# A change to a kernel

A Trainium2 kernel in raw Bass. Each change is traced through the code before it is run; then its result is given, and at the end why.

## The inputs

From the reference program:

~~~python
D_MODEL = 1024
BATCH = 1
SEQ = 512
DEPTH = 2
N_EVEN = (DEPTH + 1) // 2
N_ODD = DEPTH // 2
D_FF = 2816
MIX_WIDTH = D_MODEL
HALF = MIX_WIDTH // 2
CONV_WIDTH = 4
RG_WIDTH = HALF
RG_BLOCKS = 8
RG_BLK = RG_WIDTH // RG_BLOCKS
RG_C = 8.0
ML_HEADS = 4
ML_DH = HALF // ML_HEADS
ML_CHUNK = 64
ML_NORM_EPS = 1e-6
RK_WIDTH = HALF
RK_HEADS = 8
RK_DH = RK_WIDTH // RK_HEADS
RK_DECAY_LORA = 32
RK_A_LORA = 32
RK_G_LORA = 64
RK_NORM_EPS = 64e-5
GLA_HEADS = 4
GLA_DK = 64
GLA_DV = HALF // GLA_HEADS
GLA_GATE_LORA = 16
GLA_TAU = 16.0
GLA_CHUNK = 64
GLA_NORM_EPS = 1e-5
DEEPNORM_ALPHA = (2.0 * DEPTH) ** 0.25
DEEPNORM_BETA = (8.0 * DEPTH) ** -0.25
LN_EPS = 1e-5
EVEN_SIZES = (RG_WIDTH, RG_WIDTH, 2 * HALF, HALF, HALF, 2 * ML_HEADS)
EVEN_IN = sum(EVEN_SIZES)
RK_SIZES = (RK_WIDTH, RK_WIDTH, RK_WIDTH, RK_DECAY_LORA, RK_A_LORA, RK_G_LORA)
RK_IN = sum(RK_SIZES)
GLA_SIZES = (GLA_HEADS * GLA_DK, GLA_HEADS * GLA_DK, HALF, GLA_GATE_LORA, HALF)
GRID_W = 64
NA_KH = 8
def setup_inputs(seed=0):
    out = dict(first_inputs(seed))
    for name, value in second_inputs(seed + 1).items():
        if name != "x":
            out[name + "_2"] = value
    return out
def setup_inputs(seed=0):
    import zlib
    import numpy as np
    out = dict(_drawn_inputs(seed))
    spreads = {}
    factors = {'mem_norm_g_2': 2.716}
    for name, (base, spread) in spreads.items():
        noise = np.random.default_rng([zlib.crc32(name.encode()), seed]).standard_normal(out[name].shape)
        drawn = base * np.exp(spread * noise) if base else spread * noise
        out[name] = __import__('jax').numpy.asarray(drawn.astype(out[name].dtype))
    for name, factor in factors.items():
        out[name] = (out[name] * factor).astype(out[name].dtype)
    return out
~~~

## The kernel

This version passes the check below. Parts that the changes do not touch are left out, as marked.

~~~python
from contextlib import ExitStack, nullcontext
import numpy as np
import concourse.bass as bass
from concourse import mybir
from dataclasses import dataclass
F32 = mybir.dt.float32
F32R = mybir.dt.float32r
ALU = mybir.AluOpType
ACT = mybir.ActivationFunctionType
AX_X = mybir.AxisListType.X
P = 128
S = 512
# ... lines 13 to 35 left out
    def __init__(self, sem, base=PRIME):
        self.sem, self.base = sem, base
    def at(self, n):
        return self.base + n
# ... lines 40 to 62 left out
    at = 0
# ... lines 64 to 114 left out
    at, out = 0, {}
# ... lines 116 to 124 left out
        at = start[name]
# ... lines 126 to 155 left out
    def wait(self, n=None):
# ... lines 157 to 177 left out
def program(nc, t):
# ... lines 179 to 182 left out
    with ctx:
# ... lines 184 to 196 left out
        cols = sb("cols", [P, n_cols])
# ... lines 198 to 202 left out
        bank = [ctx.enter_context(nc.psum_tensor(f"bank{b}", [P, S], F32)) for b in range(8)]
# ... lines 204 to 229 left out
        qk_ready, vt_ready, vt_psum, rows_ready, frame_ready, u_ready = (
            signal(n) for n in ("qk_ready", "vt_ready", "vt_psum", "rows_ready", "frame_ready", "u_ready"))
        score_ready, weight_arg, weight_ready, floor_ready, masked = (
            signal(n) for n in ("score_ready", "weight_arg", "weight_ready", "floor_ready", "masked"))
        attended, h_ready, y_ready, pair_ready = (signal(n) for n in ("attended", "h_ready", "y_ready", "pair_ready"))
# ... lines 235 to 263 left out
        def for_chunks(eng, n, body, unroll=2, peel=2):
            turns = max(0, (n - peel) // unroll)
# ... lines 266 to 269 left out
            else:
                turns = 0
# ... lines 272 to 284 left out
        def linear(pe, out, s, at, kts, hi, lo, first=True, last=True, group=True):
            wh, wl = (w_hi[:, s, :], w_lo[:, s, :]) if isinstance(s, int) else s
            for n, k in enumerate(kts):
# ... lines 288 to 290 left out
                mm = pe.matmul(out, wl[:, w], hi(k), start=False, stop=last and n == len(kts) - 1,
                               skip_group_check=not group)
# ... lines 293 to 298 left out
        with nc.Block() as block:
            @block.sync
            def _(sp):
# ... lines 302 to 310 left out
                sp.dma_start(cols[:, :], t["cols"]).then_inc(loads_done, 16)
# ... lines 312 to 469 left out
        def centre_vector(dve, n, scale, b, before=BEFORE, shift=SHIFT):
# ... lines 471 to 509 left out
        def half_stats(pe, nb, t):
# ... lines 511 to 514 left out
            pe.matmul(b[:, HS:S], const["mean_d"], nb.sq[:, 1, halves[t]], start=False, stop=True,
                      skip_group_check=True).then_inc(half_means[nb.p].sem, 1)
# ... lines 517 to 842 left out
        def even_mixer(l):
            n0 = c_next[0]
            c_next[0] = n0 + EVEN_TILES // 2
            with ExitStack() as scope:
# ... lines 847 to 849 left out
                def at(kb, *shape, rows=P):
                    n = int(np.prod(shape))
                    ap = arena[0:rows, kb * 256:kb * 256 + n]
                    return ap.rearrange("p (a b) -> p a b", b=shape[-1])
                U = at(0, 4, S)
                QK = at(16, 8, S)
                O = at(40, 4, S)
                VT = at(48, S // P, S)
# ... lines 858 to 861 left out
        def even_project(n0, at, U, QK, O, VT, fr, rate, ucol):
# ... lines 863 to 871 left out
            with stage_block(True) as block:
# ... lines 873 to 878 left out
                def _(pe):
# ... lines 880 to 899 left out
                    def turn_u():
                        pe.wait_ge(frame_ready.sem, frame_ready.at(1))
# ... lines 902 to 916 left out
                def _(act):
# ... lines 918 to 933 left out
                    for j in range(n):
                        if j > 1:
                            split(j // 2, j % 2)
                        if j == 0:
                            lam = cols[:, col_at["rg_lambda"]:col_at["rg_lambda"] + 4]
# ... lines 939 to 975 left out
                        elif j == QKK + 1:
                            act.wait_ge(centred.sem, centred.at(1))
                            act.wait_ge(gates_ready.sem, gates_ready.at(16))
                            for st in range(NS):
                                act.wait_ge(vt_psum.sem, vt_psum.at(st + 1))
                                act.activation(VT[:, st, :], bank[4 + st][:, :], ACT.Copy).then_inc(vt_ready.sem, 1)
# ... lines 982 to 998 left out
                def _(dve):
# ... lines 1000 to 1028 left out
                    for j in range(n):
# ... lines 1030 to 1033 left out
                        if j == 1:
                            lam = cols[:, col_at["rg_lambda"]:col_at["rg_lambda"] + 4]
# ... lines 1036 to 1043 left out
                        elif j == RGG:
# ... lines 1045 to 1052 left out
                            dve.tensor_tensor(fr[:, 2, :], rows[:, 0, :], fr[:, 1, :], ALU.subtract).then_inc(frame_ready.sem, 1)
                            dve.wait_ge(frame_ready.sem, frame_ready.at(1))
# ... lines 1055 to 1081 left out
            end_stage(bank_free0=7, bank_free1=6, psum_ready=4, act_chain=4, decay_ready=1, gates_ready=16, inflow_ready=1,
                      y_ready=4, u_ready=4, qk_ready=8, rows_ready=1, frame_ready=1, centred=1, vt_psum=NS + 1, vt_ready=NS,
                      dve_chain=6 * 8 + 3 + 6 + 4 + 8 + 4 * 3, **lead_counts())
        def mlstm(at, U, QK, O, VT, fr, ucol):
            H4, ST = 4, S // P
            scale = float(P) ** -0.5
            W = [at(56 + 8 * m, ST, S) for m in range(2)]
# ... lines 1089 to 1091 left out
            def span(st):
                return slice(st * P, S)
            def score_at(st):
                return bank[min(st, 2)][:, span(st)] if st < 3 else bank[2][:, 0:P]
            with stage_block() as block:
                @block.tensor
                def _(pe):
# ... lines 1099 to 1104 left out
                    def scores(h):
                        pe.wait_ge(inflow_ready.sem, inflow_ready.at(ST * h))
                        for st in range(ST):
                            mm = pe.matmul(score_at(st), QK[:, 4 + h, st * P:(st + 1) * P], QK[:, h, span(st)],
                                           start=True, stop=True)
                        mm.then_inc(score_ready.sem, 1)
                    def sums(h):
                        pe.wait_ge(h_ready.sem, h_ready.at(h))
                        for st in range(ST):
                            pe.wait_ge(masked.sem, masked.at(ST * h + st + 1))
                            pe.matmul(bank[4][:, span(st)], VT[:, st, h * P:(h + 1) * P], W[h % 2][:, st, span(st)],
                                      start=st == 0, stop=st == ST - 1)
                            mm = pe.matmul(bank[5][:, span(st)], const["ones"], W[h % 2][:, st, span(st)],
                                           start=st == 0, stop=st == ST - 1)
                        mm.then_inc(attended.sem, 1)
                    def mean(h):
                        pe.wait_ge(h_ready.sem, h_ready.at(h + 1))
# ... lines 1122 to 1127 left out
                    scores(0)
                    for h in range(H4 + 1):
# ... lines 1130 to 1137 left out
                        if h + 1 < H4:
                            scores(h + 1)
                @block.scalar
                def _(act):
                    def weights(h):
                        act.wait_ge(psum_ready.sem, psum_ready.at(h + 1))
                        act.wait_ge(h_ready.sem, h_ready.at(h - 1))
                        act.activation(EM[:, h % 2, :], bank[7][:, :], ACT.Exp, scale=-1.0).then_inc(floor_ready.sem, 1)
                        act.wait_ge(weight_arg.sem, weight_arg.at(h + 1))
                        for st in range(ST):
# ... lines 1148 to 1185 left out
                def _(dve):
                    ch = Chain(dve, dve_chain)
                    def weight_args(h):
                        dve.wait_ge(psum_ready.sem, psum_ready.at(h + 1))
                        dve.wait_ge(attended.sem, attended.at(h - 1))
                        for st in range(ST):
# ... lines 1192 to 1194 left out
                    def weigh(h):
                        dve.wait_ge(score_ready.sem, score_ready.at(h + 1))
                        dve.wait_ge(weight_ready.sem, weight_ready.at(h + 1))
                        for st in range(ST):
# ... lines 1199 to 1209 left out
                    def divide(h):
                        dve.wait_ge(decay_ready.sem, decay_ready.at(2 * h + 2))
                        dve.wait_ge(rest_ready.sem, rest_ready.at(h - 1))
                        dve.tensor_tensor(H[:, h % 2, :], bank[4][:, :], EM[:, h % 2, :], ALU.mult).then_inc(h_ready.sem, 1)
# ... lines 1214 to 1239 left out
                def _(pool):
                    for h in range(H4 + 1):
                        if h < H4:
                            for st in range(ST):
                                pool.wait_ge(inflow_ready.sem, inflow_ready.at(ST * h + st + 1))
                                d = W[h % 2][:, st, st * P:(st + 1) * P]
                                pool.affine_select(out=d, in_=d, pattern=[[1, P]], compare_op=ALU.is_ge, fill=0.0,
                                                   base=0, channel_multiplier=-1).then_inc(masked.sem, 1)
# ... lines 1248 to 1253 left out
            end_stage(psum_ready=H4, score_ready=H4, weight_arg=H4, weight_ready=H4, inflow_ready=ST * H4, floor_ready=H4,
                      masked=ST * H4, attended=H4, gates_ready=H4, decay_ready=2 * H4, h_ready=H4, mean_ready=H4, centred=H4,
# ... lines 1256 to 1262 left out
                def at(kb, *shape, rows=P):
                    n = int(np.prod(shape))
                    ap = arena[0:rows, int(kb * 256):int(kb * 256) + n]
                    return ap if len(shape) == 1 else ap.rearrange("p (a b) -> p a b", b=shape[1])
# ... lines 1267 to 1274 left out
        def gla(n0, at, RK, one_less, OG, GO, lora, scan_reset):
            n = ODD_TILES // 2
            C, NB, H4 = 64, S // P, 4
            NC = S // C
# ... lines 1279 to 1284 left out
            VT = at(72, NB, S)
            K2T = at(80, 2, S)
            ST = at(84, NC + 1, 2 * P)
# ... lines 1288 to 1294 left out
            with stage_block(True) as block:
# ... lines 1296 to 1306 left out
                def _(pe):
# ... lines 1308 to 1326 left out
                    def turn_k():
                        pe.wait_ge(decay_ready.sem, decay_ready.at(3))
                        pe.wait_ge(vt_ready.sem, vt_ready.at(NB))
                        for b in range(NB):
# ... lines 1331 to 1335 left out
                    def scores(bb):
                        if bb:
                            pe.wait_ge(masked.sem, masked.at(1))
                        for b in (2 * bb, 2 * bb + 1):
                            for h in range(H4):
                                f, k, tok = slice(64 * (h % 2), 64 * (h % 2) + 64), h // 2, slice(b * P, (b + 1) * P)
                                to = 256 * (b % 2) + P * k
                                mm = pe.matmul(bank[6 + h % 2][:, to:to + P], GK[f, k, tok], GQ[f, k, tok],
                                               start=True, stop=True)
                        mm.then_inc(score_ready.sem, 1)
                    def key_values(bb):
                        pe.wait_ge(vt_ready.sem, vt_ready.at(NB + 2))
                        if bb:
                            pe.wait_ge(masked.sem, masked.at(2))
                        for b in (2 * bb, 2 * bb + 1):
                            for c in range(2):
                                tok = slice(C * c, C * c + C)
                                for h in range(H4):
                                    f, k = slice(64 * (h % 2), 64 * (h % 2) + 64), h // 2
                                    src = 256 * (b % 2) + P * k + 64 * (h % 2)
                                    to = 256 * (b % 2) + P * k
                                    mm = pe.matmul(bank[4 + 2 * bb + c][f, to:to + P], K2T[tok, b // 2, src:src + 64],
                                                   VT[tok, b, h * P:(h + 1) * P], start=True, stop=True)
                        mm.then_inc(qk_ready.sem, 1)
                    def two_heads(k):
                        pe.wait_ge(masked.sem, masked.at(2))
                        pe.wait_ge(state_ready.sem, state_ready.at(2 * NC))
                        for h in (2 * k, 2 * k + 1):
                            for b in range(NB):
                                pe.matmul(bank[4 + h][:, b * P:(b + 1) * P], VT[:, b, h * P:(h + 1) * P],
                                          AT[:, b, h * P:(h + 1) * P], start=b == 0, stop=False, skip_group_check=True)
                        for c in range(NC):
                            for r in range(2):
                                f, tok = slice(64 * r, 64 * r + 64), slice(c * C, (c + 1) * C)
                                mm = pe.matmul(bank[4 + 2 * k + r][:, tok], ST[f, c, k * P:(k + 1) * P], GQ[f, k, tok],
                                               start=False, stop=c % 2 == 1, skip_group_check=True)
# ... lines 1372 to 1377 left out
                    for j in range(6, n + 1):
# ... lines 1379 to 1385 left out
                        elif j == 9:
                            turn_k()
                            scores(0)
                        elif j == 10:
                            scores(1)
# ... lines 1391 to 1399 left out
                def _(act):
# ... lines 1401 to 1414 left out
                    def copy_v(b):
                        act.wait_ge(vt_psum.sem, vt_psum.at(b + 1))
                        act.activation(VT[:, b, :], bank[(6, 7, 4, 5)[b]][:, :], ACT.Copy).then_inc(vt_ready.sem, 1)
# ... lines 1418 to 1421 left out
                    for j in range(n):
# ... lines 1423 to 1442 left out
                        elif j == 7:
                            act.wait_ge(frame_ready.sem, frame_ready.at(1))
                            act.activation(E1[:, :, :], CUM[:, :, :], ACT.Exp, scale=tau).then_inc(gates_ready.sem, 1)
                            act.activation(E2[:, :, :], CUM[:, :, :], ACT.Exp, scale=-tau).then_inc(gates_ready.sem, 1)
                            act.activation(dec[:, :, :], CUM[:, :, C - 1::C], ACT.Exp, scale=tau)
                            act.wait_ge(frame_ready.sem, frame_ready.at(2))
                            act.activation(K2[:, :, :], Z[:, :, :], ACT.Exp, scale=tau).then_inc(gates_ready.sem, 1)
                        elif j == 8:
                            for m in range(2):
                                act.wait_ge(vt_psum.sem, vt_psum.at(NB + m + 1))
# ... lines 1453 to 1459 left out
                def _(dve):
                    ch = Chain(dve, dve_chain)
                    split = ahead(split_lo, dve, n0, n, 1)
                    mu = cols[:, col_at["rk_mu"]:col_at["rk_mu"] + 13]
                    ka = cols[:, col_at["rk_k_a"]:col_at["rk_k_a"] + 4]
# ... lines 1465 to 1481 left out
                    def mask_scores(bb):
                        m = mask[:, :].bitcast(mybir.dt.uint32).unsqueeze(1).broadcast_to([P, 2, P])
                        dve.wait_ge(score_ready.sem, score_ready.at(bb + 1))
                        for b in (2 * bb, 2 * bb + 1):
                            for r in range(2):
                                src = bank[6 + r][:, 256 * (b % 2):256 * (b % 2) + 256]
                                ins = dve.copy_predicated(AT[:, b, :].rearrange("p (k r s) -> p k r s", k=2, r=2)[:, :, r, :],
                                                          m, src.rearrange("p (k s) -> p k s", k=2))
                        ins.then_inc(masked.sem, 1)
                    def states(bb):
                        dve.wait_ge(qk_ready.sem, qk_ready.at(bb + 1))
                        for c in range(4 * bb, 4 * bb + 4):
                            if c:
                                dve.wait_ge(state_ready.sem, state_ready.at(2 * c))
                            for k in range(2):
                                src = 256 * (c // 2 % 2) + P * k
                                dve.scalar_tensor_tensor(
                                    out=ST[:, c + 1, k * P:(k + 1) * P], in0=ST[:, c, k * P:(k + 1) * P],
                                    scalar=dec[:, k, c:c + 1], in1=bank[4 + 2 * bb + c % 2][:, src:src + P],
                                    op0=ALU.mult, op1=ALU.add).then_inc(state_ready.sem, 1)
                    for j in range(n):
# ... lines 1503 to 1506 left out
                        if j == 5:
# ... lines 1508 to 1514 left out
                            ins.then_inc(frame_ready.sem, 1)
                            dve.wait_ge(frame_ready.sem, frame_ready.at(1))
                            for k in range(2):
                                cum = CUM[:, k, :].rearrange("p (c s) -> p c s", s=C)
                                ins = dve.tensor_tensor(Z[:, k, :].rearrange("p (c s) -> p c s", s=C),
                                                        cum[:, :, C - 1:C].broadcast_to([P, NC, C]), cum, ALU.subtract)
                            ins.then_inc(frame_ready.sem, 1)
                        elif j == 7:
# ... lines 1523 to 1529 left out
                            dve.wait_ge(vt_psum.sem, vt_psum.at(NB))
                            ch.add(dve.memset(AT[:, :, :], 0.0))
                            ch.add(dve.memset(ST[:, 0, :], 0.0))
                            ch.wait()
                        elif j == 8:
                            mask_scores(0)
                        elif j == 9:
                            mask_scores(1)
# ... lines 1538 to 1544 left out
            end_stage(bank_free0=7, bank_free1=6, product_ready=1, psum_ready=1, vt_psum=NB + 2, decay_ready=3,
                      vt_ready=NB + 2, score_ready=2, qk_ready=2, masked=2, state_ready=2 * NC, attended=H4, act_chain=2,
                      gates_ready=5, frame_ready=2, dve_chain=2 + 13 + 3, **lead_counts())
        def rwkv(at, RK, one_less, OG, GO, lora, reset):
            C, NB, H8 = 32, S // P, 8
            NC = S // C
# ... lines 1551 to 1554 left out
            TT = at(50, C, 32)
            last = at(54, 4, NC)
            masks = at(54.25, 2 * P + C)
            strict, incl, low = masks[:, 0:P], masks[:, P:2 * P], masks[:, 2 * P:2 * P + C]
            rwkv_features(at, RK, one_less, KD, BI, BV, last, masks, kappa, lora, reset)
            rwkv_solve(at, KD, BI, TT, low, OG, GO)
            rwkv_chunks(at, RK, KD, BI, TT, last, strict, incl)
            rwkv_output(at, RK, KD, BV, lora)
        def rwkv_features(at, RK, one_less, KD, BI, BV, last, masks, kappa, lora, reset):
            C = 32
# ... lines 1565 to 1569 left out
            with stage_block() as block:
# ... lines 1571 to 1576 left out
                def _(pe):
                    def low_rank(k):
                        w = slice(k * P, (k + 1) * P)
# ... lines 1580 to 1604 left out
                def _(act):
# ... lines 1606 to 1611 left out
                    def decays(k):
                        cum, cp = CUM[:, k, :], CP[:, k, :]
                        act.wait_ge(frame_ready.sem, frame_ready.at(k + 1))
                        act.wait_ge(r_scaled.sem, r_scaled.at(k - 1))
                        ch.add(act.activation(CE[:, k % 2, :], cum, ACT.Exp, scale=-kappa))
                        ch.add(act.activation(last[:, k, :], cum[:, C - 1::C], ACT.Exp, scale=-kappa))
# ... lines 1618 to 1636 left out
                def _(dve):
                    ch = Chain(dve, dve_chain)
                    def early(k):
# ... lines 1640 to 1649 left out
                        dve.tensor_tensor(CP[:, k, :], CUM[:, k, :], LW[:, k, :], ALU.subtract).then_inc(frame_ready.sem, 1)
# ... lines 1651 to 1659 left out
                    def keys(k):
# ... lines 1661 to 1664 left out
                        dve.tensor_tensor(BI[:, k, :], KD[:, k, :], A[:, k, :], ALU.mult).then_inc(h_ready.sem, 1)
                    def factors(k):
# ... lines 1667 to 1670 left out
                        dve.wait_ge(h_ready.sem, h_ready.at(k + 1))
# ... lines 1672 to 1685 left out
            end_stage(rows_ready=1, gates_ready=4, psum_ready=4, square_ready=4, square_used=4, product_ready=4,
                      attended=4, h_ready=4, scale_ready=8, scaled=4, frame_ready=4, decay_ready=4, r_scaled=4, rest_ready=4, dve_chain=4 * 5, act_chain=4 * 2)
        def rwkv_solve(at, KD, BI, TT, low, OG, GO):
            C, NB, H8 = 32, S // P, 8
            LT = at(72, 32, C)
            LS = at(76, C, C)
            T = at(80, C, C)
            prod = at(84, C * C)
            sq, rs = at(88, 2, S), at(92, 2, S)
            H4 = 4
            with stage_block() as block:
                @block.tensor
                def _(pe):
# ... lines 1699 to 1707 left out
                    for b in range(NB):
                        tok = slice(b * P, (b + 1) * P)
                        pe.wait_ge(masked.sem, masked.at(2 * b - 2))
                        for k in range(4):
                            for r in range(2):
                                f = slice(64 * r, 64 * r + 64)
                                mm = pe.matmul(bank[2 * (b % 2) + r][:, k * P:(k + 1) * P], KD[f, k, tok], BI[f, k, tok],
                                               start=True, stop=True)
                                if k == 3:
                                    mm.then_inc(score_ready.sem, 1)
# ... lines 1718 to 1721 left out
                    pe.wait_ge(masked.sem, masked.at(2 * NB))
                    warm(pe, 0, 27)
                @block.scalar
                def _(act):
# ... lines 1726 to 1737 left out
                    def gain(h):
                        act.wait_ge(y_ready.sem, y_ready.at(h + 1))
                        act.activation(OG[:, h, :], OG[:, h, :], ACT.Copy, scale=col("gla_norm_g", h)).then_inc(h_ready.sem, 1)
                        act.wait_ge(h_ready.sem, h_ready.at(h + 1))
# ... lines 1742 to 1761 left out
                def _(dve):
# ... lines 1763 to 1765 left out
                    ch.add(dve.memset(T[:, :, :].rearrange("p s t -> p (s t)")[:, 0::C + 1], 1.0))
                    for g in range(2 * NB):
                        dve.wait_ge(score_ready.sem, score_ready.at(g + 1))
                        for c in range(4):
                            p = slice(C * c, C * c + C)
                            src = bank[g % 4][p, :].rearrange("p (h s) -> p h s", h=4)[:, :, C * c:C * c + C]
                            ins = dve.tensor_tensor(LT[p, 4 * g:4 * g + 4, :], src,
                                                    low[p, :].unsqueeze(1).broadcast_to([C, 4, C]), ALU.mult)
                        ins.then_inc(masked.sem, 1)
                    dve.wait_ge(masked.sem, masked.at(2 * NB))
                    ch.add(dve.transpose(LS[:, :, :], LT[:, :, :].rearrange("p h s -> p s h")))
                    ch.wait()
                    for i in range(C - 1):
                        rest = C - 1 - i
                        pr = prod[:, 0:(i + 1) * rest].rearrange("p (j s) -> p j s", s=rest)
                        ch.add(dve.tensor_tensor(pr, T[:, 0:i + 1, i:i + 1].broadcast_to([P, i + 1, rest]),
                                                 LS[:, i:i + 1, i + 1:C].broadcast_to([P, i + 1, rest]), ALU.mult))
                        ch.wait()
                        ch.add(dve.tensor_tensor(T[:, 0:i + 1, i + 1:C], T[:, 0:i + 1, i + 1:C], pr, ALU.subtract))
                        ch.wait()
                    dve.transpose(TT[:, :, :], T[:, :, :].rearrange("p s t -> p t s"))
            end_stage(masked=2 * NB, score_ready=2 * NB, dve_chain=3 + 2 * (C - 1), mean_ready=H4, centred=H4,
                      square_ready=H4, square_used=H4, scale_ready=2 * H4, y_ready=H4, h_ready=H4, rounded=H4, rest_ready=H4)
        def rwkv_chunks(at, RK, KD, BI, TT, last, strict, incl):
            C, NB, H8 = 32, S // P, 8
            ident = const["identity"]
            M, A1, A2, BD = (at(56 + 4 * n, H8, P) for n in range(4))
            KDT, VT, BT, KT2, U, U1, SA = (at(72 + 2 * n, S) for n in range(7))
            B2, K2, W1 = (at(86 + 2 * n, 4, P) for n in range(3))
            ST = at(92, 5, 4 * 64)
            DS = at(97, 4 * 64)
# ... lines 1797 to 1816 stand in the diff
                        if 1 <= x <= 2:
                            pe.wait_ge(decay_ready.sem, decay_ready.at(2 * b + x))
                        pe.wait_ge(vt_ready.sem, vt_ready.at(4 * b + x - 1))
# ... lines 1820 to 1830 stand in the diff
                        scores(b, 1)
                        pe.wait_ge(state_ready.sem, state_ready.at(4 * b + 1))
                        scores(b, 2)
                        pe.wait_ge(masked.sem, masked.at(3 * b + 1))
                        pe.wait_ge(vt_ready.sem, vt_ready.at(4 * b + 4))
                        for h in TURNS:
                            mm = pe.matmul(bank[0][:, cells(h)], M[:, h, :], VT[:, cells(h)], start=True, stop=True)
                        mm.then_inc(attended.sem, 1)
                        pe.wait_ge(frame_ready.sem, frame_ready.at(b + 1))
                        for h in TURNS:
                            f, k = heads(h)
                            mm = pe.matmul(bank[1][f, k * P:(k + 1) * P], KDT[:, cells(h)], BD[:, h, :],
                                           start=True, stop=True)
                        mm.then_inc(attended.sem, 1)
                        pe.wait_ge(masked.sem, masked.at(3 * b + 2))
                        pe.wait_ge(u_ready.sem, u_ready.at(3 * b + 1))
                        for h in TURNS:
                            mm = pe.matmul(bank[2][:, cells(h)], BD[:, h, :], U[:, cells(h)], start=True, stop=True)
                        mm.then_inc(attended.sem, 1)
                        pe.wait_ge(u_ready.sem, u_ready.at(3 * b + 3))
                        pe.wait_ge(masked.sem, masked.at(3 * b + 3))
                    def steps(b):
                        for c in range(4):
                            g = 4 * b + c
                            p = slice(C * c, C * c + C)
                            pe.wait_ge(state_ready.sem, state_ready.at(g + 1))
                            for h in TURNS:
                                f, k = heads(h)
                                mm = pe.matmul(bank[3 - 3 * (h // 4)][p, k * 64:k * 64 + 64], W1[f, k, p],
                                               ST[f, g % 5, k * 64:k * 64 + 64], start=True, stop=True)
                            mm.then_inc(qk_ready.sem, 1)
                            for h in TURNS:
                                f, k = heads(h)
                                pe.matmul(bank[4][f, k * 64:k * 64 + 64], KT2[p, cells(h)], VT[p, cells(h)], start=k == 0,
                                          stop=False, skip_group_check=True)
                            pe.wait_ge(h_ready.sem, h_ready.at(g + 1))
                            for h in TURNS:
                                f, k = heads(h)
# ... lines 1869 to 1897 stand in the diff
                    def turned(b, x):
                        out, bk = ((KDT, 6), (BT, 7), (KT2, 6), (VT, 7))[x]
                        act.wait_ge(vt_psum.sem, vt_psum.at(4 * b + x + 1))
                        act.activation(out[:, :], bank[bk][:, :], ACT.Copy).then_inc(vt_ready.sem, 1)
                    def leave(b):
                        for r, bk in ((0, 5), (1, 2)):
                            f = slice(64 * r, 64 * r + 64)
                            ins = act.activation(KD[f, :, b * P:(b + 1) * P],
                                                 bank[bk][f, :].rearrange("p (k t) -> p k t", k=4), ACT.Copy)
                        ins.then_inc(y_ready.sem, 1)
                    for b in range(NB):
                        for x in range(3 if b else 4):
                            turned(b, x)
                        if b:
# ... lines 1912 to 1920 left out
                    act.wait_ge(pair_ready.sem, pair_ready.at(NB))
                    leave(NB - 1)
                @block.gpsimd
                def _(pool):
                    pool.memset(BD[:, :, :], 0.0).then_inc(pool_zero.sem, 1)
                    def ends(b):
                        tok = slice(b * P, (b + 1) * P)
                        if b:
                            pool.wait_ge(vt_psum.sem, vt_psum.at(4 * b - 1))
                        for out, src, off in ((B2, BI, 0), (K2, RK, 4)):
                            for k in range(4):
                                o = out[:, k, :].rearrange("p (c s) -> p c s", s=C)
                                i = src[:, off + k, tok].rearrange("p (c s) -> p c s", s=C)
                                e = last[:, k, 4 * b:4 * b + 4].unsqueeze(2).broadcast_to([P, 4, C])
# ... lines 1935 to 1937 left out
                    for b in range(NB):
                        if b + 1 < NB:
                            ends(b + 1)
                        for c in range(4):
                            g = 4 * b + c
                            pool.wait_ge(state_ready.sem, state_ready.at(g + 1))
                            e = last[:, :, g:g + 1].broadcast_to([P, 4, 64])
                            pool.tensor_tensor(DS[:, :].rearrange("p (k i) -> p k i", k=4),
                                               ST[:, g % 5, :].rearrange("p (k i) -> p k i", k=4), e, ALU.mult)\
                                .then_inc(rest_ready.sem, 1)
                @block.vector
                def _(dve):
                    dve.memset(ST[:, 0, :], 0.0).then_inc(state_ready.sem, 1)
                    dve.wait_ge(pool_zero.sem, pool_zero.at(1))
                    def mask_scores(b, x):
                        out, m = ((M, strict), (A1, incl), (A2, incl))[x]
# ... lines 1954 to 1969 stand in the diff
                        mask_scores(b, 2)
                        dve.wait_ge(u_ready.sem, u_ready.at(3 * b + 3))
                        for c in range(4):
                            g = 4 * b + c
                            p = slice(C * c, C * c + C)
                            dve.wait_ge(qk_ready.sem, qk_ready.at(g + 1))
                            for r in range(2):
                                out, u1 = (a[p, :].rearrange("p (k r i) -> p k r i", k=4, r=2)[:, :, r, :] for a in (SA, U1))
                                ins = dve.scalar_tensor_tensor(
                                    out=out, in0=bank[3 - 3 * r][p, 0:256].rearrange("p (k i) -> p k i", k=4),
                                    scalar=-1.0, in1=u1, op0=ALU.mult, op1=ALU.subtract)
                            ins.then_inc(h_ready.sem, 1)
                            dve.wait_ge(psum_ready.sem, psum_ready.at(g + 1))
# ... lines 1983 to 1988 stand in the diff
                      rest_ready=4 * NB)
        def rwkv_output(at, RK, Y, BV, lora):
            sq, rs = at(56, 4, S), at(64, 4, S)
            with stage_block() as block:
                @block.tensor
                def _(pe):
                    for k in range(4):
                        pe.matmul(bank[4 + k][:, :], const["half_mean"], Y[:, k, :], start=True, stop=True)\
                            .then_inc(mean_ready.sem, 1)
                    for k in range(4):
                        pe.matmul(bank[k][:, :], lora[64:P, k * P:(k + 1) * P], RK[64:P, 12, :], start=True, stop=True)\
                            .then_inc(gates_ready.sem, 1)
                        pe.wait_ge(square_ready.sem, square_ready.at(k + 1))
                        pe.matmul(bank[4 + k][:, :], const["half_mean"], sq[:, k, :], start=True, stop=True)\
# ... lines 2003 to 2102 left out
        def finish_scalar(act, work, n, b, after=0):
# ... lines 2104 to 2107 left out
        def finish_pool(pool, work, after=0):
# ... lines 2109 to 2113 left out
        def finish_tensor(pe, work, after=0):
# ... lines 2115 to 2121 left out
        M = 256
# ... lines 2123 to 2255 left out
        def attend(l, Q, KM, VM, o_hi, o_lo, work, factor):
# ... lines 2257 to 2286 left out
            with ExitStack() as scope:
# ... lines 2288 to 2302 left out
                half = [slice(64 * r, 64 * r + 64) for r in range(2)]
# ... lines 2304 to 2318 left out
                with stage_block() as block:
                    @block.sync
                    def _(sp):
                        def load_bias(p):
# ... lines 2323 to 2325 left out
                            for r in range(2):
                                if p:
                                    sp.wait_ge(score_ready.sem, score_ready.at(2 * unit(p - 1, 1) + r + 1))
# ... lines 2329 to 2352 left out
                    def _(pe):
# ... lines 2354 to 2378 left out
                        def scores(p, d=0):
                            kind, hp, y = pairs_[p]
                            u = unit(p, d)
                            if u:
                                pe.wait_ge(score_ready.sem, score_ready.at(2 * u))
                            for v in range(2):
                                for r in range(2):
                                    f = half[r]
                                    if kind == "d" and not d:
                                        if v:
                                            continue
                                        out, q, k = slice(0, S), Q[f, QB, y::4], Q[f, KB, :]
                                    elif kind == "d":
                                        out, q, k = slice(v * P, (v + 1) * P), Q[f, QB + 1 + v, y::4], Q[f, KB + 1 + v, y::4]
                                    else:
                                        n = 2 * y + v
                                        out, tok = slice(v * 256, (v + 1) * 256), slice(n * P, (n + 1) * P)
                                        if kind == "a":
                                            at = 8 * first_col[n]
                                            q, k = Q[f, QA + hp, tok], Q[f, KA + hp, at:at + 256]
                                        else:
                                            q, k = Q[f, QM + hp, tok], KM[f, hp, :]
                                    mm = pe.matmul(bank[r][:, out], q, k, start=True, stop=True)
                            mm.then_inc(psum_ready.sem, 1)
                        def turn(p):
                            pe.wait_ge(scaled.sem, scaled.at(2 * p + 2))
                            if p:
                                pe.wait_ge(u_ready.sem, u_ready.at(p))
                            else:
                                pe.wait_ge(vt_ready.sem, vt_ready.at(NT))
                            for r in range(2):
                                for j in range(width(p) // P):
                                    out = bank[2 + r][:, j * P:(j + 1) * P] if j < 4 else \
                                        bank[5][:, 256 * r + (j - 4) * P:256 * r + (j - 3) * P]
                                    mm = pe.transpose(out, SC[:, 2 * (p % 2) + r, j * P:(j + 1) * P], ident)
                            mm.then_inc(masked.sem, 1)
                        def values(p):
                            kind, hp, y = pairs_[p]
                            pe.wait_ge(u_ready.sem, u_ready.at(p + 1))
                            pe.wait_ge(o_ready.sem, o_ready.at(p))
                            n = width(p) // P
                            for j in range(n):
                                for r in range(2):
                                    if kind == "d":
                                        v = VB[:, 0, j, half[r]] if j < 4 else VB[:, j - 3, y, half[r]]
                                        out, first, last = slice(0, P), j == 0, j == n - 1
                                    else:
                                        at = 64 * (2 * hp + r)
                                        v = VA[:, 4 * y + j, at:at + 64] if kind == "a" else VM[:, j % 2, at:at + 64]
                                        out, first, last = slice(j // 2 * P, j // 2 * P + P), j % 2 == 0, j % 2 == 1
                                    mm = pe.matmul(bank[4][half[r], out], v, PT[:, 2 * (p % 2) + r, j * P:(j + 1) * P],
                                                   start=first, stop=last, skip_group_check=True)
                            mm.then_inc(attended.sem, 1)
# ... lines 2432 to 2447 left out
                        for n in range(NT):
                            turn_values(n)
                            gate_steps(n, n + 1)
                            if n == 0:
                                scores(0)
                            elif n == 6:
                                scores(0, 1)
                        for p in range(N2 + 1):
                            if p + 1 < N2:
                                scores(p + 1)
                            gate_steps(NT if p == 0 else steps_by(2 * p - 1), steps_by(2 * p))
                            if p + 1 < ND:
                                scores(p + 1, 1)
                            gate_steps(steps_by(2 * p), steps_by(2 * p + 1))
                            if p < N2:
                                turn(p)
                            if p:
                                values(p - 1)
# ... lines 2466 to 2468 left out
                        for j in range(NP):
# ... lines 2470 to 2472 left out
                            if j == 0:
                                for k in range(KT):
                                    pe.wait_ge(split_ready.sem, split_ready.at(k + 1))
                                    for v in range(2):
                                        mm = linear(pe, bank[v][:, :], c % 2, (v * KT + k) * P, [k], hi, lo, first=k == 0,
                                                    last=k == KT - 1)
                                        if k == KT - 1:
                                            mm.then_inc((frame_ready if v == 0 else chunk_used).sem, 1)
# ... lines 2481 to 2483 left out
                            for v in range(2):
                                mm = linear(pe, bank[2 * u + v][:, :], c % 2, v * KT * P, range(KT), hi, lo)
                                mm.then_inc((frame_ready if v == 0 else chunk_used).sem, 1)
                        finish_tensor(pe, work)
                    @block.scalar
                    def _(act):
# ... lines 2490 to 2505 left out
                        def copies(p):
                            act.wait_ge(masked.sem, masked.at(p + 1))
# ... lines 2508 to 2554 left out
                        for j in range(NP):
                            for v in range(2):
                                if v == 0:
                                    act.wait_ge(frame_ready.sem, frame_ready.at(j + 1))
# ... lines 2559 to 2565 left out
                    def _(dve):
                        ch = Chain(dve, dve_chain)
                        def add_bias(p, d=0):
                            u = unit(p, d)
                            dve.wait_ge(psum_ready.sem, psum_ready.at(u + 1))
                            if not d:
                                dve.wait_ge(masked.sem, masked.at(p - 1))
                            at = slice(S, 768) if d else slice(0, S)
                            for r in range(2):
# ... lines 2575 to 2582 left out
                                ins.then_inc(score_ready.sem, 1)
                        def tops(p):
                            n = parts(p)
                            for r in range(2):
                                dve.wait_ge(score_ready.sem, score_ready.at(2 * unit(p, 1) + r + 1))
# ... lines 2588 to 2640 left out
                        def sum_two(n):
                            m = mg[:, n % 2, :]
                            dve.wait_ge(pair_ready.sem, pair_ready.at(n + 1))
                            dve.tensor_tensor(m, m, part[:, n % 2, :], ALU.add).then_inc(h_ready.sem, 1)
                        def join(n):
                            v = n % 2
                            dve.wait_ge(state_ready.sem, state_ready.at(n + 1))
                            dve.wait_ge(h_ready.sem, h_ready.at(n + 1))
# ... lines 2649 to 2693 left out
                end_stage(vt_psum=NT, vt_ready=NT, score_ready=2 * NU, psum_ready=NU, u_ready=N2, masked=N2, attended=N2,
                          top_ready=2 * N2, weight_ready=2 * N2, scaled=2 * N2, y_ready=KT, o_rounded=N2,
                          o_ready=N2, gate_psum=3 * KT // 2, gates_ready=3 * KT, act_ready=KT, branch_ready=NP, rounded=KT,
                          split_ready=KT, frame_ready=NP, pair_ready=KT, state_ready=KT, h_ready=KT, dve_chain=2 * N2, **FINISH)
        def conv_ffn(l, work, post):
# ... lines 2699 to 2701 left out
            with ExitStack() as scope:
# ... lines 2703 to 2707 left out
                def ccol(name, n):
                    at = col_at[name] + n
                    return cols[:, bass.ds(at, 1)]
                with stage_block() as block:
# ... lines 2712 to 2716 left out
                    def _(pe):
# ... lines 2718 to 2723 left out
                        def up(i, u):
                            s, j = (n0 + u) % 2, i * 2 + u
                            pe.wait_ge(lo_ready.sem, j + (PRIME + n0 + 1))
                            pe.wait_ge(frame_ready.sem, frame_ready.at(-1) + j)
# ... lines 2728 to 2748 left out
                    def _(act):
                        split = ahead(split_hi, act, n0, FT, 1)
                        def taps(i, u):
# ... lines 2752 to 2757 left out
                            act.wait_ge(frame_ready.sem, frame_ready.at(1) + j)
# ... lines 2759 to 2785 left out
                    def _(dve):
# ... lines 2787 to 2794 left out
                        def outer(i, u):
# ... lines 2796 to 2809 left out
                            ins.then_inc(frame_ready.sem, 1)
# ... lines 2811 to 2880 left out
        at = 64 * (b % 2)
# ... lines 2882 to 2892 left out
        at = np.broadcast_to(kr - r + 7, seen.shape), np.where(seen, key - col + 15, 0)
# ... lines 2894 to 2932 left out
~~~

## The check

Each version is built for the chip and then run in the instruction-level simulator with its race detector on. The run must end, and the outputs must be finite and agree with the reference within bounds. A version can fail by a data race, a semaphore race, a deadlock, NaN or inf, wrong values, a read of memory that it has not written, or a refusal by the build. The simulator fills memory that was never written with NaN and refuses most reads of bytes that still belong to an earlier tile. The race detector takes semaphore waits and drains, with what follows from them, as order. Queue order serves between TensorE's matmuls and transposes, except in the row-tile case below; on another engine it does not order a compute instruction's write after an earlier compute instruction's read, whatever the distance. It also counts as data races, when nothing orders them, two engines on one PSUM bank and 32-partition quadrant, reads included; two matmuls from different row tiles of one tiling mode into one bank and quadrant; and two Pool instructions in which different Q7 cores both read or both write the same 16 partitions, the cores being counted from each operand's start partition. A wait on an engine's compute instruction covers its earlier compute instructions. Most reads of SBUF or PSUM bytes last written under another tensor's name are refused, padding included.

## Change 1, to the kernel above

~~~diff
--- before.py
+++ after.py
@@ -1797,20 +1797,22 @@
             def heads(h):
                 return slice(64 * (h // 4), 64 * (h // 4) + 64), h % 4
             TURNS = (0, 4, 1, 5, 2, 6, 3, 7)
+            score_banks = ((1, 7), (2, 3), (4, 5))
             def cells(h):
                 at = P * (h % 4) + 64 * (h // 4)
                 return slice(at, at + 64)
             with stage_block() as block:
                 @block.tensor
                 def _(pe):
-                    def scores(b, x):
+                    def scores(b, x, turns=TURNS):
                         tok = slice(b * P, (b + 1) * P)
                         lhs, lk, rhs, rk = ((RK, 4, KD, 0), (BI, 0, RK, 0), (RK, 4, RK, 0))[x]
-                        for h in TURNS:
+                        for h in turns:
                             f, k = heads(h)
-                            mm = pe.matmul(bank[2 * x + h // 4][:, (h % 4) * P:(h % 4) * P + P],
+                            mm = pe.matmul(bank[score_banks[x][h // 4]][:, (h % 4) * P:(h % 4) * P + P],
                                            lhs[f, lk + k, tok], rhs[f, rk + k, tok], start=True, stop=True)
-                        mm.then_inc(score_ready.sem, 1)
+                        if turns[-1] == TURNS[-1]:
+                            mm.then_inc(score_ready.sem, 1)
                     def turn(b, x):
                         tok = slice(b * P, (b + 1) * P)
                         src = (lambda k: KD[:, k, tok], lambda k: B2[:, k, :], lambda k: K2[:, k, :], lambda k: RK[:, 8 + k, tok])[x]
@@ -1820,11 +1822,20 @@
                         for k in range(4):
                             mm = pe.transpose(bank[6 + x % 2][:, k * P:(k + 1) * P], src(k), ident)
                         mm.then_inc(vt_psum.sem, 1)
-                    def before(b):
-                        pe.wait_ge(h_ready.sem, h_ready.at(4 * b))
-                        scores(b, 0)
-                        for x in range(3):
-                            turn(b, x)
+                    def o(b, h, cols):
+                        f, k = heads(h)
+                        return bank[5 - 3 * (h // 4)][f, k * P + cols.start:k * P + cols.stop]
+                    def values(b):
+                        for h in TURNS:
+                            pe.matmul(o(b, h, slice(0, P)), VT[:, cells(h)], A2[:, h, :], start=h % 4 == 0, stop=False,
+                                      skip_group_check=True)
+                    def beside(b, c):
+                        if c == 0:
+                            values(b)
+                        elif b + 1 < NB and c < 3:
+                            scores(b + 1, 0, TURNS[4 * c - 4:4 * c])
+                        elif b + 1 < NB:
+                            turn(b + 1, 0)
                     def front(b):
                         turn(b, 3)
                         pe.wait_ge(y_ready.sem, y_ready.at(b))
@@ -1869,29 +1880,28 @@
                                 mm = pe.matmul(bank[4][f, k * 64:k * 64 + 64], BT[p, cells(h)], SA[p, cells(h)], start=False,
                                                stop=True, skip_group_check=True)
                             mm.then_inc(psum_ready.sem, 1)
+                            beside(b, c)
                     def output(b):
-                        def o(h, cols):
-                            f, k = heads(h)
-                            return bank[5 - 3 * (h // 4)][f, k * P + cols.start:k * P + cols.stop]
                         for h in TURNS:
-                            pe.matmul(o(h, slice(0, P)), VT[:, cells(h)], A2[:, h, :], start=h % 4 == 0, stop=False,
-                                      skip_group_check=True)
-                        for h in TURNS:
-                            pe.matmul(o(h, slice(0, P)), SA[:, cells(h)], A1[:, h, :], start=False, stop=False,
+                            pe.matmul(o(b, h, slice(0, P)), SA[:, cells(h)], A1[:, h, :], start=False, stop=False,
                                       skip_group_check=True)
                         for c in range(4):
                             at_ = b * P + C * c
                             for h in TURNS:
                                 f, k = heads(h)
-                                mm = pe.matmul(o(h, slice(C * c, C * c + C)), ST[f, (4 * b + c) % 5, k * 64:k * 64 + 64],
+                                mm = pe.matmul(o(b, h, slice(C * c, C * c + C)), ST[f, (4 * b + c) % 5, k * 64:k * 64 + 64],
                                                RK[f, k, at_:at_ + C], start=False, stop=c == 3, skip_group_check=True)
                         mm.then_inc(pair_ready.sem, 1)
-                    before(0)
+                    scores(0, 0)
+                    for x in range(3):
+                        turn(0, x)
                     for b in range(NB):
                         front(b)
                         steps(b)
                         if b + 1 < NB:
-                            before(b + 1)
+                            pe.wait_ge(masked.sem, masked.at(3 * b + 4))
+                            turn(b + 1, 1)
+                            turn(b + 1, 2)
                         output(b)
                 @block.scalar
                 def _(act):
@@ -1954,16 +1964,17 @@
                         dve.wait_ge(score_ready.sem, score_ready.at(3 * b + x + 1))
                         for v in range(2):
                             ins = dve.tensor_tensor(out[:, 4 * v:4 * v + 4, :],
-                                                    bank[2 * x + v][:, :].rearrange("p (h t) -> p h t", h=4),
+                                                    bank[score_banks[x][v]][:, :].rearrange("p (h t) -> p h t", h=4),
                                                     m.unsqueeze(1).broadcast_to([P, 4, P]), ALU.mult)
                         ins.then_inc(masked.sem, 1)
+                    def spread(b, c):
+                        p = slice(C * c, C * c + C)
+                        return dve.tensor_copy(BD[p, :, p], TT[p, :, 8 * b:8 * b + 8].rearrange("p t h -> p h t"))
+                    for c in range(4):
+                        ins = spread(0, c)
+                    ins.then_inc(frame_ready.sem, 1)
+                    mask_scores(0, 0)
                     for b in range(NB):
-                        for c in range(4):
-                            p = slice(C * c, C * c + C)
-                            ins = dve.tensor_copy(BD[p, :, p],
-                                                  TT[p, :, 8 * b:8 * b + 8].rearrange("p t h -> p h t"))
-                        ins.then_inc(frame_ready.sem, 1)
-                        mask_scores(b, 0)
                         if b:
                             dve.wait_ge(pair_ready.sem, pair_ready.at(b))
                         mask_scores(b, 1)
@@ -1983,6 +1994,11 @@
                             dve.wait_ge(rest_ready.sem, rest_ready.at(g + 1))
                             dve.tensor_tensor(ST[:, (g + 1) % 5, :], bank[4][:, 0:256], DS[:, :], ALU.add)\
                                 .then_inc(state_ready.sem, 1)
+                            if b + 1 < NB:
+                                ins = spread(b + 1, c)
+                                if c == 3:
+                                    ins.then_inc(frame_ready.sem, 1)
+                                    mask_scores(b + 1, 0)
             end_stage(y_ready=NB, score_ready=3 * NB, vt_psum=4 * NB, decay_ready=2 * NB, vt_ready=4 * NB,
                       masked=3 * NB, attended=3 * NB, frame_ready=NB, u_ready=3 * NB, state_ready=4 * NB + 1,
                       qk_ready=4 * NB, h_ready=4 * NB, psum_ready=4 * NB, pair_ready=NB, pool_zero=1,
~~~

### Trace

**Step 1. The diff by hunk.**
- Hunk 1: adds `score_banks = ((1, 7), (2, 3), (4, 5))`. `scores` gains `turns` and moves x=0 from banks 0/1 to banks 1/7. The `score_ready` increment becomes conditional.
- Hunk 2: `before` goes, with its wait on `h_ready.at(4 * b)`. `o`, `values` and `beside` are new (banks 5/2, 1/7, 6).
- Hunk 3: `beside(b, c)` is called at the end of each step, and `values` leaves `output`. The prologue becomes `scores(0, 0)` and `turn(0, 0..2)`. A wait on `masked.at(3 * b + 4)` precedes `turn(b + 1, 1)`.
- Hunk 4: the DVE mask reads from `score_banks`. `spread` copies TT into BD, and block 0 is done ahead of the loop.
- Hunk 5: `spread(b + 1, c)` goes into the step loop, and `mask_scores(b + 1, 0)` follows c=3.

**Step 2. Count of `score_ready`.** `TURNS = (0, 4, 1, 5, 2, 6, 3, 7)`.
- c=1 gives `TURNS[0:4]`, ending in 5: no increment.
- c=2 gives `TURNS[4:8]`, ending in 7: one increment.
- Default calls end in 7. Each block therefore makes three increments, matching `score_ready=3 * NB`.
- With b=0, `scores(1, 0)` makes the fourth, and `mask_scores(1, 0)` waits for `3*1 + 0 + 1 = 4`. The counts agree.

**Step 3. Row tiles in banks 1 and 7.** `heads(h)` puts h<4 on rows 0-63 and h>=4 on rows 64-127. `score_banks[x][h // 4]` sends the first to bank 1 and the second to bank 7, so two row tiles never meet in one bank. Clear.

**Step 4. Are banks 1 and 7 free when `scores(b + 1, 0)` runs?** Take b=0, c=1.
- Bank 1 last held the KDT×BD product. `front` waits on `u_ready.at(3 * b + 3)` before the steps; the consumer's own lines are left out, but that wait counts all three u products of the block.
- Bank 7 last held `turn(0, 3)`. ACT copies it in `turned(0, 3)`, the fourth `vt_ready` increment, and `front` waits on `vt_ready.at(4 * b + 4)` before its first VT matmul.

Both are free in steady state.

**Step 5. Bank 7 after the scores, steady state.** `turn(b + 1, 1)` writes `bank[6 + x % 2]`, which is bank 7, while DVE has to read heads 4-7 of `scores(b + 1, 0)` there. The line `pe.wait_ge(masked.sem, masked.at(3 * b + 4))` stands in front. For b=0 the value is 4: three masks of block 0 and `mask_scores(1, 0)`. This pairing is ordered. `turn(b + 1, 0)` at c=3 writes bank 6, which nothing else uses.

**Step 6. The same pairing in the prologue.** PE issues `scores(0, 0)`, then `for x in range(3): turn(0, x)`. Does anything stand between the scores and `turn(0, 1)`? The waits of `turn` are printed in full up to its transposes:
- `if 1 <= x <= 2: pe.wait_ge(decay_ready.sem, decay_ready.at(2 * b + x))`, here `at(1)`;
- `pe.wait_ge(vt_ready.sem, vt_ready.at(4 * b + x - 1))`, here `at(0)`, which holds from the start.

There is no wait on `masked.at(1)`. The loop's wait on `masked` begins at 4 and comes after `steps(0)`.

**Step 7. Could `decay_ready.at(1)` carry the order indirectly?** The Pool side fills B2 and K2 in `ends(b)`, the operands that turns 1 and 2 transpose. For b=0 `ends` skips its only visible wait (`if b:`). Pool starts with the BD memset, and `pool_zero` goes from Pool to DVE, not back. Lines 1935 to 1937 are left out; what is printed needs only the tail of `ends` and its first call there. No printed Pool wait depends on the DVE mask. `vt_ready` comes from ACT, whose `turned(0, 0)` waits only on `vt_psum.at(1)`, a PE event.

On the other side, DVE waits on `pool_zero.at(1)`, runs four `spread` copies, waits on `score_ready.at(1)`, then reads banks 1 and 7. Nothing makes PE wait for that read before the transposes into bank 7, and nothing makes DVE read before or after them.

So PE's four transposes cover all 512 columns of bank 7 on all partitions while DVE reads the same bank. The PSUM page of the Trainium skill says that two engines on one bank and quadrant must be separated by a semaphore, since the hardware does not arbitrate. ACT's `turned(0, 1)` also reads bank 7 after `vt_psum.at(2)`, likewise unordered with the DVE read.

Before the change x=0 used banks 0 and 1, while the turns used 6 and 7, so the prologue needed no such wait. The fault is new.

**Step 8. Consequence for values.** If the transposes land first, M for heads 4-7 is built from transposed B2, finite but wrong. DVE has a memset wait and four copies to get through before its read, so that order is plausible. The race exists whichever lands first.

**Step 9. The removed wait on `h_ready.at(4 * b)`.** It had protected bank 0, read by DVE in the steps, from the next scores. Scores no longer use bank 0. The next writer is the M×VT product in `front(b + 1)`, and the steps already wait on `h_ready.at(g + 1)` through g = 4b+3. Closed.

**Step 10. `values` moved into step 0.** It opens groups in bank 5 partitions 0-63 and bank 2 partitions 64-127, with start at h=0 and h=4.
- Readiness: A2 and the bank 5 read are covered by `masked.at(3 * b + 3)`; bank 2 by the u wait; the earlier `leave` by `y_ready.at(b)`.
- Until `output`, the writes go to banks 3, 0, 4, 1, 7 and 6, so no first-matmul flag clears bits in banks 5 or 2. The partial sums survive.

**Step 11. Early BD and M writes.** `spread(b + 1, c)` writes BD after DVE waited on `psum_ready.at(g + 1)`, a PE increment later in the queue than the last BD read in `front(b)`. M's last read is also in `front(b)`, so `mask_scores(b + 1, 0)` is covered the same way. `frame_ready` still counts once per block.

**Step 12. Deadlock.** `mask_scores(1, 0)` needs `score_ready` 4, issued at c=2 without waiting on that mask. PE then waits on `masked` 4, which DVE reaches after the state update of c=3. There is no cycle.

**Step 13. Weighing.** The steady state is well guarded, but block 0 lacks the wait between `scores(0, 0)` and `turn(0, 1)` in bank 7. The race detector judges by order, so the conflict is present on every schedule and comes at the very start of the stage. Wrong values could follow from it, but rank after it. The forecast is a data race on bank 7 between PE and DVE.

Verdict before the run: it fails with a data race (chance of passing: 4 in 100).

### Result

The version failed with a data race.

~~~text
PsumBankConflict: PSUM bank conflict (core 0): PE WRITE(bank7) and the earlier DVE READ(bank7) both use PSUM bank 7, partitions 0-31, and nothing orders them: the earlier instruction is DVE instruction #789 and engine PE is only synchronized with DVE instructions through #782.
Prior Instruction I-9348 : DVE TensorTensor out=[dt.float32@odd_arena_set+14848:[[25344, 128], [1, 512]]] in=[dt.float32@bank7_set:[[512, 128], [1, 512]], dt.float32@odd_arena_set+13888:[[25344, 128], [0, 4], [1, 128]]] op=AluOpType.mult  update:S[masked]++1
Current Instruction I-8286 :  PE Matmult wait:S[vt_ready]>=14 out=[dt.float32@bank7_set:[[512, 128], [1, 128]]] in=[dt.float32@consts_set:[[256, 128], [1, 128]], dt.float32@odd_arena_set+22016:[[25344, 128], [1, 128]]] start_tensor_calc=True stop_tensor_calc=True is_transpose=True tile_size=(128, 128) tile_position=(0, 0) 
~~~

## Trying a fix

Steps 6 and 7 found it. The DVE instruction (#789) writes M's second half from bank7 and raises `masked`; the PE transpose reads offset 22016, which is `B2`, so it is `turn(0, 1)`. The repair must supply `masked.at(1)` between `turn(0, 0)` and `turn(0, 1)`.

~~~diff
--- before.py
+++ after.py
@@ -1894,6 +1894,8 @@
                         mm.then_inc(pair_ready.sem, 1)
                     scores(0, 0)
-                    for x in range(3):
-                        turn(0, x)
+                    turn(0, 0)
+                    pe.wait_ge(masked.sem, masked.at(1))
+                    turn(0, 1)
+                    turn(0, 2)
                     for b in range(NB):
                         front(b)
~~~

The first `masked` increment follows both DVE reads of `mask_scores(0, 0)`, so the transposes into bank 7 come after them, and so does ACT's copy behind `vt_psum`. DVE needs only `pool_zero` and the already issued `scores(0, 0)`, so no cycle is visible. No semaphore total changes. The remaining risk is a later fault that this one hid, perhaps in a left-out consumer of banks 1 or 2; the printed waits cover those banks. Chance of passing: 90 in 100.

The patched version passed the check.

The run confirms that one wait on `masked.at(1)` removes the race and that no second fault shows in the simulator; the patched version was not run on a chip. The patch cures the fault and keeps `turn(0, 0)` beside the mask; only turns 1 and 2 of the prologue now wait. `B2` alone gives `turn(b, 1)`; block 0 follows because later blocks already have the wait. For banks 1 and 2 the forecast also rests on the left-out readers behind `u_ready`, so the printed waits alone do not show those banks covered. The try's "must" is too strict about the place: any order that puts the DVE read before the transposes of `turn(0, 1)` serves, for example the same wait between `scores(0, 0)` and `turn(0, 0)`.

## Why change 1 failed

The deciding rule is on the PSUM page of the Trainium skill: accesses by two engines to one bank and quadrant need a semaphore between them. Before the change the scores and the turns used different banks, so the prologue was safe without that wait. A chip could be harmed too: an actual overlap raises `PSUM_COLLISION` and can corrupt the reads, and an early transpose would overwrite the scores (not run).

The trace in hindsight. The forecast before the first run was right, for the right cause. Steps 6 and 7 decided it.

Step 5 is false in "bank 6, which nothing else uses": `turn(b, 2)` writes bank 6 and ACT copies it into `KT2`. The reuse by `turn(b + 1, 0)` is guarded by `vt_ready.at(4 * b + 3)`.

Step 6's "The loop's wait on `masked` begins at 4" holds only for the wait that the change adds. `front(0)`, also in the loop, waits on `masked.at(1)` before the product of `M`, but that wait comes after `turn(0, 1)` and does not order its transposes.

Step 7 also named ACT's `turned(0, 1)` read of bank 7 against the DVE read. The patched version does not have that conflict, since the copy follows the transposes, which now follow the mask.

Step 7's "No printed Pool wait depends on the DVE mask" is too broad: from g = 1 on, `pool.wait_ge(state_ready.sem, state_ready.at(g + 1))` waits for a DVE state update that comes after the mask. Those waits stand in the loop after `ends(1)`, so they do not touch the argument about `ends(0)`.

Steps 4 and 10 rested on the left-out consumers of the products in banks 1 and 2, step 7 on lines 1935 to 1937. The pass of the patched version supports the closings of steps 9 to 12 in the simulator.

To carry over. When a change moves a matmul output to a PSUM bank that a later write of the same engine also uses, check in the prologue as well as in the loop that a wait, direct or through other semaphores, puts the other engine's read before the second write.
